# A change to a kernel

A Trainium2 kernel in raw Bass. Each change is traced through the code before it is run; then its result is given, and at the end why.

## The inputs

From the reference program:

~~~python
D_MODEL = 2048
BATCH = 1
SEQ = 256
DEPTH = 1
HG_HEADS = 8
HG_KDIM = 128
HG_VDIM = 128
HG_QF = HG_HEADS * HG_KDIM
HG_WIDTH = HG_HEADS * HG_VDIM
HG_CHUNK = 64
AT_HEADS = 16
AT_KV_HEADS = 2
AT_HEAD_DIM = 64
AT_GROUP = AT_HEADS // AT_KV_HEADS
AT_WIDTH = AT_HEADS * AT_HEAD_DIM
AT_KV_WIDTH = AT_KV_HEADS * AT_HEAD_DIM
WINDOW = 128
BLOCK = 128
D_FF = 4 * D_MODEL
EPS = 1e-6
SPLIT_SIZES = (HG_QF, HG_QF, HG_WIDTH, HG_WIDTH, AT_WIDTH, AT_KV_WIDTH, AT_KV_WIDTH, D_MODEL, D_MODEL)
D_IN = sum(SPLIT_SIZES)
N_DIFF_HEADS = 8
DIFF_QK_DIM = 64
DIFF_V_DIM = 2 * DIFF_QK_DIM
N_DSA_HEADS = 8
DSA_HEAD_DIM = 128
N_IDX_HEADS = 16
IDX_DIM = 64
INDEX_TOPK = 256
D_FF_2 = ((8 * D_MODEL // 3 + 255) // 256) * 256
ROPE_THETA = 500000.0
ROPE_FRACTION = 4
Q_BLOCK = 128
ADA_CHUNKS = 6
RMS_EPS = 1e-6
DIFF_Q = N_DIFF_HEADS * 2 * DIFF_QK_DIM
DIFF_K = N_DIFF_HEADS * 2 * DIFF_QK_DIM
DIFF_V = N_DIFF_HEADS * DIFF_V_DIM
DSA_Q = N_DSA_HEADS * DSA_HEAD_DIM
IDX_K = IDX_DIM
def setup_inputs(seed=0):
    out = dict(first_inputs(seed))
    for name, value in second_inputs(seed + 1).items():
        if name != "x":
            out[name + "_2"] = value
    return out
def setup_inputs(seed=0):
    import zlib
    import numpy as np
    out = dict(_drawn_inputs(seed))
    spreads = {}
    factors = {'q_norm': 3.48,
     'k_norm': 3.366,
     'sinks': 6.792,
     'g_attn_pre_2': 3.259,
     'g_attn_post_2': 4.676,
     'g_ffn_pre_2': 3.479,
     'g_ffn_post_2': 4.841,
     'lambda_q1_2': 64.0,
     'lambda_k1_2': 200.0,
     'lambda_q2_2': 4.103,
     'g_diff_sub_2': 5.543}
    for name, (base, spread) in spreads.items():
        noise = np.random.default_rng([zlib.crc32(name.encode()), seed]).standard_normal(out[name].shape)
        drawn = base * np.exp(spread * noise) if base else spread * noise
        out[name] = __import__('jax').numpy.asarray(drawn.astype(out[name].dtype))
    for name, factor in factors.items():
        out[name] = (out[name] * factor).astype(out[name].dtype)
    return out
~~~

## The kernel

This version passes the check below. Parts that the changes do not touch are left out, as marked.

~~~python
from contextlib import ExitStack
import numpy as np
import concourse.bass as bass
from concourse import mybir
F32 = mybir.dt.float32
F32R = mybir.dt.float32r
I32 = mybir.dt.int32
ACT = mybir.ActivationFunctionType
ALU = mybir.AluOpType
AX = mybir.AxisListType
P = 128
T = 256
# ... lines 13 to 18 left out
SC = 3 * P
QT = (slice(0, P), slice(P, SC))
KEYS = (P, T)
Z_HQ, Z_HF, Z_HI, Z_HG, Z_AQ, Z_AK, Z_AV, Z_AK_RAW, Z_MIX = 0, 8, 16, 24, 32, 40, 42, 43, 32
Z_DQ, Z_DK, Z_DV, Z_SQ, Z_SK, Z_SV, Z_IQ, Z_IKW, Z_IK, Z_FF2 = 0, 8, 16, 24, 32, 33, 34, 42, 43, 32
# ... lines 24 to 29 left out
    def __init__(self, before, steps, wide=None):
# ... lines 31 to 74 left out
def build(nc, x, norm_mix, w_in, lb_logits, hg_norm, q_norm, k_norm, sinks, w_hg_out, w_at_out,
# ... lines 76 to 84 left out
    with ctx:
# ... lines 86 to 176 left out
        tok = at("tok", [P, 2, 2, P], F32, 172)
# ... lines 178 to 196 left out
        ps = ctx.enter_context(nc.psum_tensor("ps", [P, 8, 512], F32))
        sems = {}
        def sem(name):
            if name not in sems:
                sems[name] = ctx.enter_context(nc.semaphore(name))
            return sems[name]
# ... lines 203 to 335 left out
        ropes = ([(Z_IQ + 2 * j, 2, 0) for j in range(4)] + [(Z_SK, 1, 1), (Z_IK, 1, 0)]
# ... lines 337 to 342 left out
        def half(m):
            return slice(64 * (m % 2), 64 * (m % 2) + 64)
# ... lines 345 to 361 left out
        def _(pe):
# ... lines 363 to 397 left out
                        hi, lo = lhs(k, i * P), lhs(k, T + i * P)
                        w = slice(512 * kk, 512 * kk + 512)
                        nc.tensor.matmul(sums, hi, wh[:, slot, w], start=k == 0, stop=False)
                        nc.tensor.matmul(sums, hi, wl[:, slot, w], start=False, stop=False)
                        mm = nc.tensor.matmul(sums, lo, wh[:, slot, w], start=False, stop=k == 2 * last + 1)
                    if i:
                        mm.then_inc(half_used, 1)
                    elif h == last:
                        mm.then_inc(across_done, 1)
                for h in range(last + 1 - apart):
                    weights(h)
                    tokens(h, 0)
                    tokens(h, 1)
                    if h in after:
                        after[h]()
                for i in range(2):
                    for h in range(last + 1 - apart, last + 1):
                        if i == 0:
                            weights(h)
                        tokens(h, i)
            FULL = [(0, P), (P, P), (2 * P, P), (3 * P, P)]
            def from_hs(n, k):
                return hs[:, k, :]
            def ff_part(k, c0):
                return ff[:, k, c0:c0 + P]
            def factors_across():
                pe.wait_ge(sem("row_diagonal"), 2)
                pe.wait_ge(sem("hs_lo"), ND * FILL_FFN + 12)
                for i in range(2):
                    mm = nc.tensor.matmul(ps[:, bank(LF1.step + 1, 0), i * P:(i + 1) * P], ones[:], turned_r[:, i, :],
                                          start=True, stop=True)
                mm.then_inc(sem("norm_summed"), 1)
            def out_turn(q):
                pe.wait_ge(across_summed, 2 * q + 2)
                for i in range(2):
                    for a in range(2):
                        k = 4 * q + 2 * i + a
                        for t in range(2):
# ... lines 436 to 447 stand in the diff
                    if i:
                        mm.then_inc(sem("rows_turned"), 1)
            def rows_turns(f):
                rows_turn(f, 0, (0,))
                rows_turn(f, 1, (0,))
                rows_turn(f, 0, (1,))
                rows_turn(f, 1, (1,))
                rows_turn(f, 2)
            def turn_after(f, j):
                return lambda: rows_turn(f, j)
            def pair_sums(ns, b, part=None):
                for n in part or ns:
                    _, kind, row, _ = pair_norms[n]
                    pe.wait_ge(sem("pair_squared"), n + 1)
                    for a in range(2):
                        c = 18 - 2 * (row + a)
                        mm = nc.tensor.matmul(ps[0:20, b, 0:T], sel[:, kind, c:c + 20], psq[:, n % 2, a, :],
                                              start=(n == ns[0] and a == 0), stop=(n == ns[-1] and a == 1))
                    mm.then_inc(sem("pair_summed"), 1)
            def pair_spreads(ns, banks, part=None):
                pe.wait_ge(sem("set_inverted"), PN_SETS.index(ns) + 1)
                for i, n in enumerate(ns):
                    if part is not None and n not in part:
                        continue
                    if i >= len(banks):
                        pe.wait_ge(sem("pair_normed"), n - len(banks) + 1)
                    for a in range(2):
                        c = P * (pair_norms[n][2] + a)
                        mm = nc.tensor.matmul(ps[:, banks[i % len(banks)], a * T:(a + 1) * T],
                                              spread[:, c:c + P], factors[:], start=True, stop=True)
                    mm.then_inc(sem("pair_spread"), 1)
            def first_turn(j):
                pe.wait_ge(sem("x_normed"), 2 * (j // 2) + 2)
                if j >= 4:
                    pe.wait_ge(sem("hs_lo"), 2 * (j - 4) + 2)
                for a in range(2):
                    for t in range(2):
                        mm = nc.tensor.transpose(ps[:, 4 + j % 4, a * T + t * P:a * T + (t + 1) * P],
# ... lines 486 to 498 left out
                first_turn(j)
            step(0, 0, 0, 0, FULL, from_hs, split=(sem("hs_lo"), 0),
                 after=dict([(h, first_turn_after(4 + h)) for h in range(4)] + [(5, vectors_turn)]))
            pe.wait_ge(sem("hs_lo"), ND)
            pe.wait_ge(sem("cols_ready"), 3)
            step(4, 0, 1, 0, FULL, from_hs)
            def normed_part(k, c0):
                return hs[:, k, c0:c0 + P]
            for s in range(2, 4):
                step(4 * s, 0, s, 0, FULL, from_hs)
            for d in range(2):
                pe.wait_ge(tile_summed, 20 + 4 * d)
                across(d, 16 + 4 * d, 4, 4 * d, normed_part)
            for s in range(6, 10):
                if s < 8:
                    pe.wait_ge(sem("v_ready"), 2 * s - 10)
                step(4 * s, 0, s - 2, 0, FULL, from_hs)
            def query_sums():
                pe.wait_ge(tile_summed, 4 * 9 + 4)
                pair_sums(PN_Q, 4)
            step(40, 0, 8, 0, FULL[:2], from_hs, after={3: query_sums})
            def hg_turn(h):
                e = h % 4
                pe.wait_ge(sem("hg_prepared"), 4 * h + 4)
                if h == 0:
                    pe.wait_ge(sem("pair_normed"), 4)
                else:
                    pe.wait_ge(sem("hg_tok"), h)
                    pe.wait_ge(sem("hg_att"), h)
                for i in range(2):
                    mm = nc.tensor.transpose(ps[:, 4, i * P:(i + 1) * P], ed[:, e, i * P:(i + 1) * P], ident[:])
                mm.then_inc(sem("hg_turned"), 1)
                for i in range(2):
                    mm = nc.tensor.matmul(ps[:, 5, i * P:(i + 1) * P], eb[:, e, i * P:(i + 1) * P],
                                          ea[:, e, i * P:(i + 1) * P], start=True, stop=True)
                mm.then_inc(sem("hg_scored"), 1)
            def hg_states(h):
                pe.wait_ge(sem("hg_tok"), h + 1)
                if h:
# ... lines 538 to 548 stand in the diff
            def hg_out(h):
                pe.wait_ge(sem("hg_att"), h + 1)
                pe.wait_ge(sem("hg_state"), 3 * (h + 1))
                if h:
                    pe.wait_ge(sem("hg_out"), h)
                o = ps[:, 7, 0:T]
                for i in range(2):
                    nc.tensor.matmul(o[:, i * P:(i + 1) * P], z[:, Z_HI + h, i * P:(i + 1) * P], att[:, h % 2, i * P:(i + 1) * P],
                                     start=True, stop=False)
                    for c in range(max(1, 2 * i), 2 * i + 2):
                        mm = nc.tensor.matmul(o[:, 64 * c:64 * c + 64], st[:, h % 2, c - 1, :],
                                              ec[:, h % 4, 64 * c:64 * c + 64], start=False, stop=c == 2 * i + 1)
                mm.then_inc(sem("hg_mixed"), 1)
# ... lines 562 to 567 stand in the diff
                mm.then_inc(sem("keys_doubled"), 1)
            def values_turn():
                pe.wait_ge(sem("hg_out"), 8)
                for kt in range(2):
                    mm = nc.tensor.transpose(ps[:, 7, kt * P:(kt + 1) * P], z[:, Z_AV, kt * P:(kt + 1) * P], ident[:])
                mm.then_inc(sem("v_turned"), 1)
            def swa_scores(u):
                g, heads = unit_heads(u)
                pe.wait_ge(sem("pair_normed"), 9)
                if u:
                    pe.wait_ge(SWA["masked"], 2 * u)
                for j, m in enumerate(heads):
                    for qt in range(2):
                        mm = nc.tensor.matmul(ps[:, 4 + j, QT[qt]],
                                              z[half(m), Z_AQ + 2 * g + m // 2, qt * P:(qt + 1) * P],
                                              z[half(m), Z_AK + g // 2, 0:KEYS[qt]], start=True, stop=True)
                    mm.then_inc(SWA["scored"], 1)
            def swa_turn(u):
                pe.wait_ge(SWA["weighted"], 4 * (u + 1))
                if u:
                    pe.wait_ge(sem("swa_out_lo"), u)
                for j in range(2):
                    for i in range(3):
                        mm = nc.tensor.transpose(ps[:, 6 + j, i * P:(i + 1) * P],
                                                 smw1[:, u % 4, j, i * P:(i + 1) * P], ident[:])
                    mm.then_inc(SWA["turned"], 1)
            def swa_mix(u):
                g, heads = unit_heads(u)
                pe.wait_ge(sem("v_ready"), 5)
                pe.wait_ge(SWA["pt_ready"], 2 * (u + 1))
                for j, m in enumerate(heads):
                    dst = ps[half(m), 6, 0:T]
                    v = vt1[:, :, 64 * (g // 2):64 * (g // 2) + 64]
                    w = pt1[:, 2 * (u % 2) + j, :]
                    nc.tensor.matmul(dst[:, 0:P], v[:, 0, :], w[:, 0:P], start=True, stop=True)
                    nc.tensor.matmul(dst[:, P:T], v[:, 0, :], w[:, P:2 * P], start=True, stop=False)
                    mm = nc.tensor.matmul(dst[:, P:T], v[:, 1, :], w[:, 2 * P:3 * P], start=False, stop=True)
                    mm.then_inc(SWA["mixed"], 1)
            def heads_of_first(n):
# ... lines 607 to 672 left out
                if d in (0, 2):
                    pe.wait_ge(sem("hs_lo"), ND * FILL_MIXED + (12, 16)[d // 2])
                across(18 + d, L4.panel + 4 * d, 4, (4, 6, 0, 2)[d], mixed_part,
                       split=(sem("hs_lo"), ND * FILL_MIXED) if d == 0 else None,
                       after={2: out_turn_after(d - 1) if d else mixed_turn_after(3)})
            def ffn_chunk(c):
                t = LF1.step + 4 * c
                for s in range(4):
                    if s < 2:
                        pe.wait_ge(across_summed, 8 * c + 4 + 4 * s)
                    if (c, s) == (0, 0):
                        pe.wait_ge(sem("hs_lo"), ND * FILL_FFN + 8)
                    if (c, s) == (0, 1):
                        pe.wait_ge(sem("rooted"), 1)
                    step(LF1.panel + 4 * s, 32 * c, t + s, 0, FULL, from_hs,
                         split=(sem("hs_lo"), ND * FILL_FFN) if (c, s) == (0, 0) else None,
                         after={1: out_turn_after(3), 4: factors_across} if (c, s) == (0, 0) else {})
                pe.wait_ge(tile_summed, 4 * (t + 4) + 4)
                for d in range(4):
                    if d == 2:
                        pe.wait_ge(tile_summed, 4 * (t + 4) + 8)
                    across(22 + 4 * c + d, LF1.panel + 32 * c + 16 + 4 * d, 4, (4, 6, 0, 2)[d], ff_part,
                           split=(sem("ff_lo"), 16 * c) if d == 0 else None, apart=4 if (c, d) == (3, 3) else 0)
            for c in range(4):
                ffn_chunk(c)
            rows_turns(0)
            def index_prepare():
                pe.wait_ge(tile_summed, 4 * L8B.step + 8)
                nc.tensor.matmul(ps[:, 7, 0:T], dup[0:64, 0, :], z[0:64, Z_IKW, :], start=True, stop=True
                                 ).then_inc(sem("keys_doubled"), 1)
                for kt in range(2):
                    nc.tensor.transpose(ps[:, 6, kt * P:(kt + 1) * P], z[:, Z_SV, kt * P:(kt + 1) * P], ident[:])
                    mm = nc.tensor.transpose(ps[:, 6, 2 * P + 16 * kt:2 * P + 16 * kt + 16],
                                             z[64:80, Z_IKW, kt * P:(kt + 1) * P], ident[64:80, 64:80])
                mm.then_inc(sem("v_turned"), 1)
            def index_scores(i):
                if i == 0:
                    pe.wait_ge(sem("rope_done"), 6)
# ... lines 711 to 722 stand in the diff
                    pe.wait_ge(sem("rope_done"), 10)
                else:
                    pe.wait_ge(DSA["masked"], 2 * u)
                for j in range(2):
                    for qt in range(2):
                        mm = nc.tensor.matmul(ps[:, 4 + j, QT[qt]], z[:, Z_SQ + 2 * u + j, qt * P:(qt + 1) * P],
                                              z[:, Z_SK, 0:KEYS[qt]], start=True, stop=True)
                    mm.then_inc(DSA["scored"], 1)
            def dsa_turn(u):
                pe.wait_ge(DSA["weighted"], 4 * (u + 1))
                if u:
                    pe.wait_ge(DSA["out_hi"], u)
                for j in range(2):
                    for i in range(3):
                        mm = nc.tensor.transpose(ps[:, 6 + j, i * P:(i + 1) * P],
                                                 smw1[:, u % 4, j, i * P:(i + 1) * P], ident[:])
                    mm.then_inc(DSA["turned"], 1)
            def mix(dst, v, w):
                nc.tensor.matmul(dst[:, 0:P], v[:, 0, :], w[:, 0:P], start=True, stop=True)
                nc.tensor.matmul(dst[:, P:T], v[:, 0, :], w[:, P:2 * P], start=True, stop=False)
                return nc.tensor.matmul(dst[:, P:T], v[:, 1, :], w[:, 2 * P:3 * P], start=False, stop=True)
            def dsa_mix(u):
                pe.wait_ge(DSA["pt_ready"], 2 * (u + 1))
                for j in range(2):
                    mix(ps[:, 6, j * T:(j + 1) * T], vts, pt1[:, 2 * (u % 2) + j, :]).then_inc(DSA["mixed"], 1)
            def diff_scores(u):
                pe.wait_ge(sem("rope_done"), 16 if u < 4 else 18)
                if u:
                    pe.wait_ge(DIFF["masked"], 2 * u)
                for j in range(2):
                    for qt in range(2):
                        mm = nc.tensor.matmul(ps[:, 4 + j, QT[qt]], z[half(j), Z_DQ + u, qt * P:(qt + 1) * P],
                                              z[half(j), Z_DK + u, 0:KEYS[qt]], start=True, stop=True)
                    mm.then_inc(DIFF["scored"], 1)
            def diff_turn(u):
                pe.wait_ge(DIFF["weighted"], 4 * (u + 1))
                if u:
                    pe.wait_ge(DIFF["pt_ready"], u)
                else:
                    pe.wait_ge(DSA["out_hi"], 4)
                for i in range(3):
                    mm = nc.tensor.transpose(ps[:, 6, i * P:(i + 1) * P], smw1[:, u % 4, 0, i * P:(i + 1) * P],
                                             ident[:])
                mm.then_inc(DIFF["turned"], 1)
            def diff_mix(u):
                pe.wait_ge(DIFF["pt_ready"], u + 1)
                pe.wait_ge(sem("v_ready"), 9 if u < 4 else 11)
                if u:
                    pe.wait_ge(DIFF["out_hi"], u)
                mix(ps[:, 7, 0:T], vtd[:, :, u, :], pt1[:, u % 2, :]).then_inc(DIFF["mixed"], 1)
# ... lines 773 to 779 stand in the diff
                if n - 6 in DSA_UNITS:
                    dsa_turn(DSA_UNITS[n - 6])
                if n - 7 in DSA_UNITS:
                    dsa_mix(DSA_UNITS[n - 7])
                if n in DIFF_UNITS:
                    diff_scores(DIFF_UNITS[n])
                if n - 6 in DIFF_UNITS:
                    diff_turn(DIFF_UNITS[n - 6])
                if n - 7 in DIFF_UNITS:
                    diff_mix(DIFF_UNITS[n - 7])
                if n == 94:
                    pe.wait_ge(DIFF["masked"], 16)
                    pair_sums(PN_DIFF, 4, part=PN_DIFF[0:2])
                if n == 97:
                    pair_sums(PN_DIFF, 4, part=PN_DIFF[2:3])
                if n == 98:
                    pair_sums(PN_DIFF, 4, part=PN_DIFF[3:4])
                if n == 100:
                    pe.wait_ge(sem("spread_loaded"), 3)
                    pair_spreads(PN_DIFF, (5, 6, 7, 4))
            pe.wait_ge(across_summed, 36)
            step(L7.panel, 0, L7.step, 0, FULL, from_hs, split=(sem("hs_lo"), ND * FILL_A),
                 after={h: turn_after(0, 3 + h) for h in range(5)})
            step(L7.panel + 4, 0, L7.step + 1, 0, FULL, from_hs)
            step(L7.panel + 8, 0, L7.step + 2, 0, FULL[:2] + [(2 * P, 80)], from_hs)
            def narrow_step(i):
                p = L7N.panel + 4 * i
                if i == 0:
                    pe.wait_ge(tile_summed, 4 * L8B.step + 4)
                for h in range(8):
                    slot = (2 * p + h) % WH_SLOTS
                    pe.wait_ge(wl_ready, 2 * p + h + 9)
                    for n, (c0, m) in enumerate(FULL):
                        if h == 0 and i:
                            pe.wait_ge(sem("proj_summed"), 4 * i - 3 + n)
                        for kk in range(2):
                            k = 2 * h + kk
                            w0 = 512 * kk + c0
                            nc.tensor.matmul(ps[:, n, :], wh[:, slot, w0:w0 + m], hs[:, k, :], start=k == 0, stop=False)
# ... lines 819 to 880 left out
        def _(act):
# ... lines 882 to 1098 left out
            def hg_token(h):
                act.wait_ge(sem("hg_turned"), h + 1)
                if h >= 2:
                    act.wait_ge(sem("hg_mixed"), h - 1)
                nc.scalar.activation(tok[:, h % 2, :, :], ps[:, 4, 0:T].rearrange("p (a c) -> p a c", a=2),
# ... lines 1104 to 1106 left out
            def swa_exps(u):
                act.wait_ge(SWA["maxed"], u + 1)
                for j in range(2):
                    for qt in range(2):
                        p = smw1[:, u % 4, j, QT[qt]]
# ... lines 1112 to 1267 left out
            def index_relu(i):
                act.wait_ge(sem("idx_scored"), i + 1)
                if i >= 4:
                    act.wait_ge(sem("idx_added"), 2 * (i - 3))
                nc.scalar.activation(rl[:, i % 4, :], ps[:, 4 + i % 4, 0:SC], ACT.Relu).then_inc(sem("idx_relu"), 1)
            def exps(v, u):
                act.wait_ge(v["maxed"], u + 1)
                for j in range(2):
                    for qt in range(2):
                        p = smw1[:, u % 4, j, QT[qt]]
# ... lines 1278 to 1305 left out
            def heads_of_second(n):
                if n == 25:
                    keys_out(Z_IK, 1, 2, 7)
# ... lines 1309 to 1480 left out
        def _(dve):
# ... lines 1482 to 1551 left out
                    nc.vector.tensor_tensor(hs[:, k, T:2 * T], ts[:, k % 4, :], hs[:, k, 0:T], ALU.subtract
                                            ).then_inc(sem("hs_lo"), 1)
            def row_add(a, p_end, b, dst, src, d, r):
                if r == 0:
                    dve.wait_ge(across_done, a + 1)
                else:
                    dve.wait_ge(half_used, 2 * p_end + 4)
                c = slice(512 * d, 512 * d + 512)
                nc.vector.tensor_tensor(dst[:, r, c], src[:, r, c], ps[:, b + r, :], ALU.add).then_inc(across_summed, 1)
            def rows_add(a, p_end, b, dst, src, d):
                for r in range(2):
                    row_add(a, p_end, b, dst, src, d, r)
            def rows_gain(y, row, d, r, count):
                dve.wait_ge(sem("row_squared"), count)
                c = slice(512 * d, 512 * d + 512)
                nc.vector.tensor_tensor(y[:, r, c], y[:, r, c], row[:, c], ALU.mult).then_inc(sem("row_gained"), 1)
            def rows_reduce(i, squares, tokens=slice(0, 2)):
                dve.wait_ge(sem("row_squared"), squares)
                nc.vector.tensor_reduce(row_sum[i][:, tokens], row_sq[i].rearrange("p (r d) -> p r d", r=2)[:, tokens, :],
                                        AX.X, ALU.add).then_inc(sem("row_reduced"), 1)
            def rows_invert(i, count, tokens=slice(0, 2)):
                dve.wait_ge(sem("row_rooted"), count)
                link(nc.vector.reciprocal(row_root[i][:, tokens], row_root[i][:, tokens]))
            FIRST, OTHERS = slice(0, 1), slice(1, 2)
            FILLS = [(R_A, x_rows, a_rows, a1, mod[:, 0:ND], FILL_A), (R_F, x_back, f_rows, a2, mod[:, 48:48 + ND], FILL_F)]
            def rows_normed(f, q, r):
                i, src, dst, _, _, _ = FILLS[f]
                c = slice(512 * q, 512 * q + 512)
                nc.vector.tensor_scalar(dst[:, r, c], src[:, r, c], row_root[i][:, r:r + 1], None, ALU.mult
                                        ).then_inc(sem("rows_normed"), 1)
            def rows_value(f, j):
                _, _, _, gain, shift, fill = FILLS[f]
                dve.wait_ge(sem("rows_turned"), 8 * f + j + 9)
                for k in (2 * j, 2 * j + 1):
                    if k >= 4:
                        dve.wait_ge(sem("hs_lo"), ND * fill + k - 3)
                    nc.vector.tensor_scalar(ts[:, k % 4, :], ps[:, 4 * f + j % 4, (k % 2) * T:(k % 2 + 1) * T],
                                            gain[:, k:k + 1], shift[:, k:k + 1], ALU.mult, ALU.add
                                            ).then_inc(sem("hs_value"), 1)
# ... lines 1591 to 1598 stand in the diff
                    feed(late, 0)
                hs_low(fill, 1)
                rows_value(f, 2)
                feed(next_half, 0)
                hs_low(fill, 2)
                rows_normed(f, 2, 1)
                rows_normed(f, 3, 1)
                feed(next_half + 1, 0)
            def rows_fill_on(f, h):
                if h < 5:
                    rows_value(f, 3 + h)
                    hs_low(FILLS[f][5], 3 + h)
            def pair_invert(ns):
                dve.wait_ge(sem("set_rooted"), PN_SETS.index(ns) + 1)
                link(nc.vector.reciprocal(rstd[0:20, 1, :], rstd[0:20, 1, :]))
                link(nc.vector.tensor_copy(factors[0:20, :], rstd[0:20, 1, :]))
                nc.vector.tensor_tensor(factors[32:52, :], rstd[0:20, 1, :], factors[0:20, :], ALU.subtract
                                        ).then_inc(sem("set_inverted"), 1)
            def pair_scale(ns, banks, part=None):
                for i, n in enumerate(ns):
                    if part is not None and n not in part:
                        continue
                    t0, _, _, gain = pair_norms[n]
                    dve.wait_ge(sem("pair_spread"), n + 1)
                    nc.vector.scalar_tensor_tensor(out=z[:, t0:t0 + 2, :], in0=z[:, t0:t0 + 2, :], scalar=gain,
                                                   in1=ps[:, banks[i % len(banks)], :].rearrange(
                                                       "p (a t) -> p a t", a=2),
                                                   op0=ALU.mult, op1=ALU.mult).then_inc(sem("pair_normed"), 1)
            nc.vector.memset(ones[:], 1.0).then_inc(sem("consts_set"), 1)
            nc.vector.memset(eps, EPS).then_inc(sem("consts_set"), 1)
            nc.vector.memset(half_pi, float(np.pi / 2)).then_inc(sem("consts_set"), 1)
            nc.vector.memset(m8[:, 0, 0:2], 0.0).then_inc(wl_ready, 2 * RAW_SLOTS)
            nc.vector.memset(m8[:, 0, 2:4], 0.0).then_inc(half_used, WH_SLOTS)
            nc.vector.memset(m8[:, 0, 4:6], 0.0).then_inc(tile_summed, 8)
            nc.vector.memset(m8[:, 0, 6:8], 0.0).then_inc(ada_used, 4)
            nc.vector.memset(m8[:, 1, 0:2], 0.0).then_inc(ada_folded, 1)
            dve.wait_ge(sem("x_rooted"), 1)
            link(nc.vector.reciprocal(x_root, x_root))
# ... lines 1637 to 1745 left out
                        total(8, 0, 1, z[:, Z_AV, :], inc=3)
                    feed(8 * s + h + 4, 0)
                    if (s, h) == (6, 3):
                        dve.wait_ge(sem("hg_func"), 1)
                        for j in range(8):
                            f = z[:, Z_HF + j, :]
                            nc.vector.tensor_scalar(f, f, omlb[:, j:j + 1], lbc[:, j:j + 1], ALU.mult, ALU.add
                                                    ).then_inc(sem("hg_forget"), 1)
                    if (s, h) == (7, 2):
                        dve.wait_ge(sem("hg_func"), 3)
                        k8 = z[:, Z_HF:Z_HF + 8, :]
                        nc.vector.tensor_scalar(k8, k8, -1.0, 1.0, ALU.mult, ALU.add).then_inc(sem("hg_key"), 1)
                        dve.wait_ge(sem("masks_loaded"), 48)
                    if s == 7 and h in (3, 4, 5, 6):
                        for j in (2 * h - 6, 2 * h - 5):
                            nc.vector.tensor_tensor_scan(cum[:, j, :], scan1[:], cum[:, j, :], 0.0, ALU.mult, ALU.add
                                                         ).then_inc(sem("hg_cum"), 1)
                    if (s, h) == (7, 7):
                        dve.wait_ge(sem("hg_cum"), 8)
                        hg_shift(0, 4)
                    if (s, h) == (8, 2):
                        nc.vector.memset(att[:], 0.0).then_inc(sem("att_cleared"), 1)
                        hg_decay(0, 4, 4)
                        dve.wait_ge(sem("hg_key"), 1)
                    if s == 8 and h in (3, 4, 5, 6):
                        hg_products(h - 3)
                    if (s, h) == (9, 0):
                        link(nc.vector.memset(factors[:].bitcast(F32), 0.0))
                    if (s, h) == (10, 4):
                        pair_invert(PN_Q)
                if s < 10:
                    for n in range(4):
                        total(s - 2, 0, n, z[:, 4 * s + n, :])
            def hg_mask(h):
                dve.wait_ge(sem("hg_scored"), h + 1)
                if h >= 2:
                    dve.wait_ge(sem("hg_mixed"), h - 1)
                nc.vector.copy_predicated(att[:, h % 2, :], hmask[:], ps[:, 5, 0:T]).then_inc(sem("hg_att"), 1)
# ... lines 1784 to 1790 stand in the diff
                        dve.wait_ge(sem("hg_state"), 3 * h + c)
                        ins = nc.vector.scalar_tensor_tensor(
                            out=st[:, h % 2, c, :], in0=st[:, h % 2, c - 1, :],
                            scalar=dl[:, h % 4, c:c + 1], in1=kv, op0=ALU.mult, op1=ALU.add)
                    ins.then_inc(sem("hg_state"), 1)
            def hg_store(h):
                dve.wait_ge(sem("hg_mixed"), h + 1)
                nc.vector.tensor_copy(z[:, Z_HI + h, :], ps[:, 7, 0:T]).then_inc(sem("hg_out"), 1)
            def swa_mask(u):
                g, heads = unit_heads(u)
                b = u % 4
                if u >= 4:
                    dve.wait_ge(SWA["turned"], 2 * (u - 3))
                for j, m in enumerate(heads):
                    dve.wait_ge(SWA["scored"], 2 * u + j + 1)
                    slope = float(np.float32(2.0) ** np.float32(-8.0 * (4 * g + m + 1) / 16))
                    nc.vector.scalar_tensor_tensor(out=smw1[:, b, j, :], in0=mask[:], scalar=-slope,
                                                   in1=ps[:, 4 + j, 0:SC], op0=ALU.mult, op1=ALU.add
                                                   ).then_inc(SWA["masked"], 1)
                dve.wait_ge(SWA["masked"], 2 * u + 2)
                m3, e3 = (a[:, b, :].rearrange("p (m a) -> p m a", a=2) for a in (mx4, es4))
                for qt in range(2):
                    nc.vector.tensor_reduce(m3[:, :, qt], smw1[:, b, :, QT[qt]], AX.X, ALU.max
                                            ).then_inc(SWA["peaked"], 1)
                dve.wait_ge(SWA["peaked"], 2 * u + 2)
                sk = sink_b[:, 2 * u:2 * u + 2].unsqueeze(2).to_broadcast([P, 2, 2])
                link(nc.vector.tensor_tensor(m3, m3, sk, ALU.max))
                link(nc.vector.tensor_tensor(e3, sk, m3, ALU.subtract))
                nc.vector.tensor_scalar(nmx4[:, b, :], mx4[:, b, :], -1.0, None, ALU.mult).then_inc(SWA["maxed"], 1)
            def swa_weigh(u):
                b = u % 4
                dve.wait_ge(SWA["expd"], 5 * (u + 1))
                link(nc.vector.tensor_tensor(su4[:, b, :], su4[:, b, :], es4[:, b, :], ALU.add))
                link(nc.vector.reciprocal(rs4[:, b, :], su4[:, b, :]))
                for j in range(2):
                    for qt in range(2):
                        p = smw1[:, b, j, QT[qt]]
                        i = 2 * j + qt
# ... lines 1829 to 1971 left out
            for q in range(4):
                rows_normed(0, q, 0)
# ... lines 1974 to 1995 left out
            def index_add(i):
                dve.wait_ge(sem("idx_relu"), i + 1)
                for qt in range(2):
                    if i:
                        dve.wait_ge(sem("idx_added"), 2 * i + qt - 1)
                    nc.vector.scalar_tensor_tensor(out=sc[:, QT[qt]], in0=rl[:, i % 4, QT[qt]],
                                                   scalar=iw[:, qt, i:i + 1], in1=sc[:, QT[qt]],
                                                   op0=ALU.mult, op1=ALU.add).then_inc(sem("idx_added"), 1)
            picked = sem("picked")
            def pick(r):
# ... lines 2006 to 2008 left out
                for find in (True, False):
                    for qt in range(2):
                        if n >= 2:
                            dve.wait_ge(picked, n - 1)
                        if find:
                            ins = nc.vector.max(m8[:, qt, :], sc[:, QT[qt]])
                        else:
                            ins = nc.vector.match_replace(sc[:, QT[qt]], m8[:, qt, :], sc[:, QT[qt]], TAKEN)
# ... lines 2017 to 2023 left out
            def mask_and_max(v, u, scale, add):
# ... lines 2025 to 2031 left out
                for qt in range(2):
                    nc.vector.tensor_reduce(m3[:, :, qt], smw1[:, b, :, QT[qt]], AX.X, ALU.max
# ... lines 2034 to 2036 left out
            def dsa_weigh(u):
# ... lines 2038 to 2040 left out
                for j in range(2):
                    for qt in range(2):
                        p = smw1[:, b, j, QT[qt]]
# ... lines 2044 to 2051 left out
            def diff_weigh(u):
# ... lines 2053 to 2056 left out
                for qt in range(2):
                    p2 = smw1[:, b, 1, QT[qt]]
                    nc.vector.tensor_scalar(p2, p2, rs4[:, b, 2 + qt:3 + qt], None, ALU.mult
                                            ).then_inc(DIFF["weighted"], 1)
                for qt in range(2):
                    p1, p2 = smw1[:, b, 0, QT[qt]], smw1[:, b, 1, QT[qt]]
# ... lines 2063 to 2108 left out
            for s in range(3):
# ... lines 2110 to 2114 left out
                if s < 2:
                    for n in range(4):
                        total(L7.step + s, 0, n, z[:, Z_IQ + 4 * s + n, :])
# ... lines 2118 to 2131 left out
                rows_gain(mix_rows, ga_row, d, r, count)
            def mixed_into_x(r):
                for d in range(4):
                    c = slice(512 * d, 512 * d + 512)
                    dve.wait_ge(sem("row_gained"), 2 * d + r + 1)
                    nc.vector.scalar_tensor_tensor(out=x_back[:, r, c], in0=mix_rows[:, r, c],
                                                   scalar=row_root[R_MIXED][:, r:r + 1], in1=x_back[:, r, c],
                                                   op0=ALU.mult, op1=ALU.add).then_inc(sem("row_updated"), 1)
            last = 8 * R_MIXED
            for s in range(3):
                p = L8B.panel + 2 * s
                for h in range(4):
                    feed(2 * p + h + 4, 0)
                    if s and h == 2:
                        if s == 1:
                            dve.wait_ge(sem("row_loaded"), 16)
                        for r in range(2):
                            mixed_gain(s - 1, r, last + 2 * s - 1 + r)
                dve.wait_ge(across_copied, 2 * s + 2)
                rows_add(44 + s, p + 2, 2 * s, mix_rows, mix_rows, s)
            for r in range(2):
                mixed_gain(2, r, last + 5 + r)
            dve.wait_ge(across_copied, 8)
            row_add(47, LF2.panel, 6, mix_rows, mix_rows, 3, 0)
            rows_reduce(R_MIXED, last + 7, FIRST)
            mixed_gain(3, 0, last + 7)
            rows_invert(R_MIXED, 4, FIRST)
            dve.wait_ge(sem("xt_reloaded"), 32)
            mixed_into_x(0)
            row_add(47, LF2.panel, 6, mix_rows, mix_rows, 3, 1)
            feed(2 * LF2.panel, 0)
            rows_reduce(R_MIXED, last + 12, OTHERS)
            mixed_gain(3, 1, last + 12)
            rows_invert(R_MIXED, 5, OTHERS)
            rows_reduce(R_F, last + 11, FIRST)
            mixed_into_x(1)
            rows_invert(R_F, 6, FIRST)
            rows_normed(1, 0, 0)
# ... lines 2170 to 2176 stand in the diff
                for h in range(8):
                    feed(2 * p + h + 4, 0)
                    if u[0] + u[1] == 0:
                        rows_fill_on(1, h)
                for n in range(4):
                    total(t, 0, n, ts[:, n, :])
                for n in range(2):
                    dve.wait_ge(sem("silu_ready"), u[0] + u[1] + n + 1)
                    summed(t, 0, 2 + n)
                    nc.vector.tensor_tensor(ts[:, 2 + n, :], ts[:, 2 + n, :], gt[:, n, :], ALU.mult
                                            ).then_inc(sem("ff2_value"), 1)
                for n in range(2):
                    dve.wait_ge(sem("ff2_hi"), u[0] + u[1] + n + 1)
                    nc.vector.tensor_tensor(ff[:, u[1] + n, T:2 * T], ts[:, 2 + n, :], ff[:, u[1] + n, 0:T],
                                            ALU.subtract).then_inc(sem("ff2_lo"), 1)
            for c in range(2):
                for s in range(8):
                    gated(LF2.panel + 48 * c + 4 * s, LF2.step + 8 * c + s, (16 * c, 2 * s))
                for d in range(4):
                    p = LF2.panel + 48 * c + 32 + 4 * d
                    for h in range(8):
                        feed(2 * p + h + 4, 0)
                        if (c, d, h) == (1, 1, 0):
                            dve.wait_ge(ada_read, 12)
                            modulate(gf, 80, C_GFPOST, 0.0)
                            nc.vector.memset(row_sum[R_FF], 0.0).then_inc(sem("gain_ready"), 1)
                    if c:
                        dve.wait_ge(across_copied, 8 + 2 * d + 2)
                        rows_add(52 + d, p + 4, 2 * d, ff_rows, ff_rows, d)
            for s in range(6):
                gated(LF2.panel + 96 + 4 * s, LF2.step + 16 + s, (32, 2 * s))
            def ff_into_x(r):
                for d in range(4):
                    c = slice(512 * d, 512 * d + 512)
                    dve.wait_ge(sem("row_gained"), 8 + 2 * d + r + 1)
                    nc.vector.scalar_tensor_tensor(out=x_back[:, r, c], in0=ff_rows[:, r, c],
                                                   scalar=row_root[R_FF][:, r:r + 1], in1=x_back[:, r, c],
                                                   op0=ALU.mult, op1=ALU.add).then_inc(sem("row_updated"), 1)
# ... lines 2215 to 2237 left out
def constants():
# ... lines 2239 to 2253 left out
    dist = np.concatenate([(qt * P + p)[:, None] - np.arange(KEYS[qt])[None, :] for qt in range(2)], axis=1)
# ... lines 2255 to 2285 left out
~~~

## The check

Each version is built for the chip and then run in the instruction-level simulator with its race detector on. The run must end, and the outputs must be finite and agree with the reference within bounds. A version can fail by a data race, a semaphore race, a deadlock, NaN or inf, wrong values, a read of memory that it has not written, or a refusal by the build. The simulator fills memory that was never written with NaN and refuses most reads of bytes that still belong to an earlier tile.

## Change 1, to the kernel above

~~~diff
--- before.py
+++ after.py
@@ -436,12 +436,13 @@
                             mm = nc.tensor.transpose(ps[:, (4, 6, 0, 2)[q] + i, a * T + t * P:a * T + (t + 1) * P],
                                                      x_rows[:, t, k * P:(k + 1) * P], ident[:])
                     mm.then_inc(sem("rows_turned"), 1)
+            NORMED_AS = [((0, 1, 2, 3), (4, 5, 6, 7)), ((0, 1, 2, 5), (3, 4, 6, 7))]
             def rows_turn(f, j, tokens=(0, 1)):
                 src, b = (a_rows, f_rows)[f], 4 * f + j % 4
                 if j >= 4:
                     pe.wait_ge(sem("hs_value"), ND * f + 2 * (j - 4) + 2)
                 for i in tokens:
-                    pe.wait_ge(sem("rows_normed"), 8 * f + 4 * i + j // 2 + 1)
+                    pe.wait_ge(sem("rows_normed"), 8 * f + NORMED_AS[f][i][j // 2] + 1)
                     for a in range(2):
                         mm = nc.tensor.transpose(ps[:, b, a * T + i * P:a * T + (i + 1) * P],
                                                  src[:, i, (2 * j + a) * P:(2 * j + a + 1) * P], ident[:])
@@ -538,11 +539,10 @@
                     pe.wait_ge(sem("hg_state"), 3 * h)
                 else:
                     pe.wait_ge(sem("v_ready"), 4)
-                for c in (0, 2, 1):
+                for c in (0, 1, 2):
                     r = half(c)
-                    if c == 1:
-                        pe.wait_ge(sem("hg_kv"), 2 * h + 1)
-                    mm = nc.tensor.matmul(ps[:, 6, c * P:(c + 1) * P], tok[r, h % 2, c // 2, :],
+                    mm = nc.tensor.matmul(ps[:, (6, 4)[c % 2], c * P + c % 2 * P:(c + 1) * P + c % 2 * P],
+                                          tok[r, h % 2, c // 2, :],
                                           z[r, Z_HI + h, c // 2 * P:c // 2 * P + P], start=True, stop=True)
                     if c:
                         mm.then_inc(sem("hg_kv"), 1)
@@ -562,6 +562,7 @@
             def keys_double():
                 pe.wait_ge(sem("masks_loaded"), 48)
                 pe.wait_ge(sem("hg_tok"), 8)
+                pe.wait_ge(sem("hg_state"), 24)
                 for h in range(2):
                     mm = nc.tensor.matmul(ps[:, 4, h * T:(h + 1) * T], dup[:, h, :], z[:, Z_AK_RAW, :],
                                           start=True, stop=True)
@@ -711,12 +712,13 @@
                     pe.wait_ge(sem("v_ready"), 7)
                     pe.wait_ge(sem("keys_ready"), 2)
                 if i >= 4:
-                    pe.wait_ge(sem("idx_relu"), i - 3)
-                for qt in range(2):
-                    mm = nc.tensor.matmul(ps[:, 4 + i % 4, QT[qt]],
-                                          z[half(i), Z_IQ + i // 2, qt * P:(qt + 1) * P],
-                                          z[half(i), Z_IK, 0:KEYS[qt]], start=True, stop=True)
-                mm.then_inc(sem("idx_scored"), 1)
+                    pe.wait_ge(sem("idx_relu"), i - 2)
+                for j in (i, i + 1):
+                    for qt in range(2):
+                        mm = nc.tensor.matmul(ps[:, 4 + j % 4, QT[qt]],
+                                              z[half(j), Z_IQ + j // 2, qt * P:(qt + 1) * P],
+                                              z[half(j), Z_IK, 0:KEYS[qt]], start=True, stop=True)
+                    mm.then_inc(sem("idx_scored"), 1)
             def dsa_scores(u):
                 if u == 0:
                     pe.wait_ge(sem("idx_relu"), 16)
@@ -773,7 +775,7 @@
             def heads_of_second(n):
                 if n == 25:
                     index_prepare()
-                if 33 <= n < 49:
+                if n in range(33, 49, 2):
                     index_scores(n - 33)
                 if n in DSA_UNITS:
                     dsa_scores(DSA_UNITS[n])
@@ -1591,8 +1593,10 @@
             def rows_fill(f, next_half, late=None):
                 fill = FILLS[f][5]
                 rows_normed(f, 0, 1)
+                rows_normed(f, 1, 1)
                 rows_value(f, 0)
-                rows_normed(f, 1, 1)
+                if f:
+                    rows_normed(f, 3, 0)
                 hs_low(fill, 0)
                 rows_value(f, 1)
                 if late is not None:
@@ -1784,7 +1788,7 @@
             def hg_advance(h):
                 dve.wait_ge(sem("hg_kv"), 2 * h + 2)
                 for c in range(3):
-                    kv = ps[:, 6, c * P:(c + 1) * P]
+                    kv = ps[:, (6, 4)[c % 2], c * P + c % 2 * P:(c + 1) * P + c % 2 * P]
                     if c == 0:
                         ins = nc.vector.tensor_copy(st[:, h % 2, 0, :], kv)
                     else:
@@ -2170,7 +2174,6 @@
             rows_normed(1, 1, 0)
             rows_reduce(R_F, last + 16, OTHERS)
             rows_normed(1, 2, 0)
-            rows_normed(1, 3, 0)
             rows_invert(R_F, 7, OTHERS)
             rows_fill(1, 2 * LF2.panel + 2, late=2 * LF2.panel + 1)
             def gated(p, t, u):
~~~

### Trace

1. Hunks in order.
- `rows_turn`: its wait on `rows_normed` now goes through the table `NORMED_AS`.
- `hg_states`: order (0, 1, 2), c=1 moves from bank 6 to bank 4, and the inner `hg_kv` wait is removed.
- `keys_double`: a new wait `hg_state` >= 24.
- `index_scores`: two heads per call, with wait `idx_relu` >= i-2.
- `heads_of_second`: calls the index scores every second n.
- `rows_fill`: `rows_normed(f,1,1)` moves earlier, and `rows_normed(1,3,0)` is now issued inside it.
- `hg_advance`: reads the new `kv` addresses.
- Before `rows_fill(1, ...)`: `rows_normed(1,3,0)` is removed.

2. Do the table numbers match the order of increments?
- For f=0, the loop `rows_normed(0, q, 0)` gives 1..4. The fill gives (q0,r1)=5, (q1,r1)=6, (q2,r1)=7, (q3,r1)=8. The table row ((0,1,2,3),(4,5,6,7)) plus 1 gives exactly these.
- For f=1, `rows_normed(1,0,0)`, `(1,1,0)`, `(1,2,0)` give 9, 10, 11. The fill gives (q0,r1)=12, (q1,r1)=13, (q3,r0)=14, (q2,r1)=15, (q3,r1)=16.
- The table asks token 0 for 8+1, 8+2, 8+3, 8+6=14, and token 1 for 12, 13, 15, 16. All eight agree.

3. Does the new DVE order deadlock with PE?
- `rows_value(f,0)` waits `rows_turned` >= 8f+9. That needs turn j=0 with both tokens, so counts 1 and 5 (or 9 and 12), which are issued before it.
- `rows_value(f,2)` needs turn j=2, quarter 1: counts 6 or 13, also issued earlier.
- Turn j=4 needs quarter 2, and j=6 needs quarter 3. The last increments in `rows_fill` come before `rows_fill_on`, which consumes j=3 onward.
- Turn j=4 also waits `hs_value` >= ND*f+2, given by `rows_value(f,0)`. No cycle appears.

4. Is `rows_normed(1,3,0)` safe at its later place?
- It reads `x_back[:,0]` and `row_root[R_F][:,0:1]`. The intervening `rows_invert(R_F,7,OTHERS)` writes only column 1.
- `ff_into_x` updates `x_back` far later on the same DVE queue, behind the gated steps that need turned rows. It writes `f_rows` row 0, quarter 3, whose printed reader waits for 14.

5. Index scores, first trip i=0.
- Heads 0 and 1 go to banks 4 and 5, behind `rope_done` 6, `v_ready` 7 and `keys_ready` 2. `ropes` lists four query pairs plus two keys, so six cover all 8 query tiles, and head 1's tile too.
- i=2 uses banks 6 and 7, last used by `index_prepare` and released by the same `v_ready` and `keys_ready` waits.

6. Later trips.
- i=4 writes banks 4 and 5, last read by relu 0 and 1, so it needs count 2 = i-2. i=8 needs relus up to 5, count 6 = i-2. i=14 writes banks 6 and 7 after relus 10 and 11, count 12. These are right.
- `range(33,49,2)` gives i=0,2,..,14, so sixteen increments of `idx_scored`, in order. `dsa_scores(0)` still gets its 16 relus.
- Do the two halves collide? Head i uses rows 0-63 and head i+1 rows 64-127, as different row tiles, but in different banks. Banks repeat every four heads, with equal parity, and behind a relu.
- Could the earlier demand stall? At i=4 PE needs relu 1, whose scores came in the first call. At i=14 it needs relu 11, scored at i=10. Relu k waits `idx_added` 2(k-3), older work. The ACT and DVE placements are left out, but every demand is at least one whole call old.

7. `hg_states` addresses.
- c=0: bank 6, 0:128. c=1: bank 4, start 128+128=256, end 384. c=2: bank 6, 256:384. `hg_advance` computes the same expression, and `tok`/`z` slices are unchanged.
- `hg_kv` increments come from c=1 and c=2, two per head. The only printed reader waits for 2h+2, which comes on c=2's completion. By the Trainium skill's TensorE page matmuls complete in program order, so c=0 and c=1 are done too.

8. The removed wait kept row tile 64 from racing row tile 0 in bank 6. The Trainium skill's PSUM page says that two row tiles may not write one bank at once. Now c=0 and c=2 share rows 0-63 in bank 6, and c=1 alone has bank 4. The hazard that the wait guarded is gone.

9. Bank 4 sharing: is `hg_states(h)` c=1 clear of `hg_token(h)`? It waits `hg_tok` >= h+1, so ACT has finished reading turn h. Columns 0:256 and 256:384 are disjoint in any case.

10. Is `hg_turn(h+1)` clear of `hg_advance(h)`? The turn writes bank 4, columns 0:256, behind `hg_tok` and `hg_att` >= h+1, neither of which names `hg_state`. DVE may still be reading bank 4, 256:384. The PSUM page of the Trainium skill makes this a bank collision even on disjoint columns.
- If PE issues `hg_out(h)` before `hg_turn(h+1)`, its wait `hg_state` >= 3(h+1) orders the read. In the other order, nothing printed does.
- The reverse case, turn(h+1) before states(h), would put c=1 beside `hg_token(h+1)` on ACT.
- The calls in `heads_of_first` are in lines left out, so this remains open.

11. `keys_double` writes all of bank 4. For h=7, `hg_advance(7)` brings `hg_state` to 24, three per head over eight heads, so the new wait is reachable and closes the overlap. It cannot deadlock if `hg_states(7)` is issued earlier on PE and `hg_advance(7)` does not stand on DVE behind work that needs this call or what follows it on PE. `hg_tok` >= 8 already places the call after turn 7, though the exact order is unseen. Later `swa_scores` in bank 4 wait for `pair_normed` 9, downstream of the doubled keys.

12. First use: `hg_turn(0)` waits `pair_normed` 4, which releases bank 4 from the query sums before states(0) writes there.

13. Weighing: the counts, index banks and row order all close. The riskiest new access is the DVE read of bank 4 in `hg_advance`. Against `keys_double`, `pe.wait_ge(sem("hg_state"), 24)` closes it. Against the next `hg_turn`, only `hg_out`'s `pe.wait_ge(sem("hg_state"), 3 * (h + 1))` can close it, if issued between. The forecast is a pass, with a bank conflict as the main alternative.

Verdict before the run: it passes the check (chance of passing: 60 in 100).

### Result

The version failed with a data race.

~~~text
PsumBankConflict: PSUM bank conflict (core 0): DVE READ(ps) and the earlier PE WRITE(ps) both use PSUM bank 4, partitions 0-31, and nothing orders them: the earlier instruction is PE instruction #1400 and engine DVE is only synchronized with PE instructions through #1386.
Prior Instruction I-2663 :  PE Matmult out=[dt.float32@ps_set+2176:[[4096, 128], [1, 128]]] in=[dt.float32@ident_79_set:[[128, 128], [1, 128]], dt.float32@ed_103_set+384:[[1024, 128], [1, 128]]] start_tensor_calc=True stop_tensor_calc=True is_transpose=True tile_size=(128, 128) tile_position=(0, 0)  update:S[hg_turned]++1
Current Instruction I-20139 : DVE TensorScalarPtr wait:S[hg_state]>=1 out=[dt.float32@st_109_set+128:[[768, 128], [1, 128]]] in=[dt.float32@st_109_set:[[768, 128], [1, 128]], dt.float32@dl_106_set+1:[[16, 128], [1, 1]], dt.float32@ps_set+2304:[[4096, 128], [1, 128]]] op0=AluOpType.mult reverse0=False op1=AluOpType.add reverse1=False apply_transpose=False is_tensor_scalar_addr=False is_scalar_tensor_tensor=True is_tensor_tensor_scan=False negate_second_output=False  update:S[hg_state]++1
~~~

## Trying a fix

Step 10 found it: the earlier write is `hg_turn(1)`'s second transpose (2176 is bank 4, column 128; `ed` +384), the read `hg_advance(0)` at c=1 (2304, column 256). The moved c=1 needs `hg_state` >= 3h in `hg_turn`, which also covers ACT's next `hg_token`.

~~~diff
--- before.py
+++ after.py
@@ -527,4 +527,5 @@
                     pe.wait_ge(sem("hg_tok"), h)
                     pe.wait_ge(sem("hg_att"), h)
+                    pe.wait_ge(sem("hg_state"), 3 * h)
                 for i in range(2):
                     mm = nc.tensor.transpose(ps[:, 4, i * P:(i + 1) * P], ed[:, e, i * P:(i + 1) * P], ident[:])
~~~

Three increments per head make 3h the end of `hg_advance(h - 1)`, so its bank 4 read precedes turn h. The new risk is deadlock, if some turn is issued before `hg_states(h - 1)` or the advance stands behind work needing that turn. For h=1 the message speaks against both: DVE reached the read synchronized only through #1386, before transpose #1400. Later heads likely repeat that order. A fault hidden in the index or row hunks is the smaller risk. Chance of passing: 83 in 100.

The patched version passed the check.

The run confirms the cause and shows no further fault; it was not on a chip. The patch cures the race and keeps the split banks. It gives up all overlap of `hg_turn(h)` with `hg_advance(h - 1)`, slightly more than needed: `3 * h - 1` already covers c=1, and the bank 5 scores could precede the wait. The forecast's order of later heads was a guess at left-out lines.

## Why change 1 failed

The rule that decides is in the message and in the PSUM page that step 10 names: two engines may not use one bank and quadrant together, even at disjoint columns. Before the change all three products lay in bank 6, which `hg_turn` never touches, and the wait in `hg_states` for `hg_state` kept the next head's products behind the DVE's reads. A run on a chip could go wrong: for such collisions that page reports status 1004, with mostly wrong data for colliding readers (not run).

The trace in hindsight. Step 10 reached the exact pair and said "In the other order, nothing printed does", then left it open. Step 13 forecast a pass on the unchecked assumption that `hg_out(h)` lies between.

The printed code spoke against that. With `hg_turn(h+1)` before `hg_states(h)`, c = 1 could meet `hg_token(h+1)` in bank 4. With it after `hg_states(h)` but before `hg_out(h)`, it could meet `hg_advance(h)`. Without a further wait, only fully serial heads were safe, while `hg_turn` carries its own wait `pe.wait_ge(sem("hg_att"), h)`, which a preceding `hg_out` of the last head would make redundant. The double buffers `tok[:, h % 2` and `att[:, h % 2` and the waits `hg_mixed` >= h - 1 also point to overlapped heads.

Step 9's "disjoint in any case" is no protection within a bank; only its `hg_tok` wait holds. No step paired `hg_advance(h)` with the ACT read in `hg_token(h+1)`, a further possible bank 4 conflict (not run). The patched version orders that pair too, since `hg_token` waits for `hg_turned`.

To carry over. When a matmul result moves into a PSUM bank that another stage uses, check that every access to that bank and quadrant by another engine is ordered with the new write and the new read, by its own wait or through a chain of waits. If only an intervening call could order them, test that order against the waits and double buffers around it.
